# A change to a kernel

A Trainium2 kernel in Tile. Each change is traced through the code before it is run; then its result is given, and at the end why.

## The inputs

From the reference program:

~~~python
D_MODEL = 2048
BATCH = 1
SEQ = 256
DEPTH = 1
GLA_HEADS = 4
GLA_DK = D_MODEL // 8
GLA_DV = D_MODEL // 4
GLA_KEY = GLA_HEADS * GLA_DK
GLA_VAL = GLA_HEADS * GLA_DV
GLA_GATE_RANK = 16
GLA_TAU = 16.0
GLA_CHUNK = 64
HY_WIDTH = D_MODEL
HY_ORDER = 2
HY_SHORT = 3
HY_EMB = 33
HY_FILTER_HIDDEN = 64
HY_FAST_DECAY = 0.3
HY_SLOW_DECAY = 1.5
HY_DECAY_TARGET = 1e-2
HY_FILTER_OUT = HY_ORDER * 2 * HY_WIDTH
N_BRANCH = 2
D_FF = 4 * D_MODEL
LN_EPS = 1e-5
DEEPNORM_ALPHA = (2 * DEPTH) ** 0.25
DEEPNORM_BETA = (8 * DEPTH) ** -0.25
IN_SPLIT_SIZES = (GLA_KEY, GLA_KEY, GLA_VAL, GLA_VAL, GLA_GATE_RANK, GLA_GATE_RANK, 3 * HY_WIDTH, N_BRANCH * D_MODEL)
IN_WIDTH = sum(IN_SPLIT_SIZES)
kernel_name = 'hybrid_gla_hyena_deepnorm_block'
~~~

The reference program's inputs, by name, type and shape:

~~~text
x: float32 [1, 256, 2048]
w_in: float32 [1, 2048, 16416]
gla_wa2_f: float32 [1, 16, 1024]
gla_ba_f: float32 [1, 1024]
gla_wa2_b: float32 [1, 16, 1024]
gla_ba_b: float32 [1, 1024]
gla_norm_g: float32 [1, 2048]
w_gla_o: float32 [1, 2048, 2048]
hy_conv_w: float32 [1, 3, 6144]
hy_conv_b: float32 [1, 6144]
hy_w1: float32 [1, 33, 64]
hy_b1: float32 [1, 64]
hy_w2: float32 [1, 64, 64]
hy_b2: float32 [1, 64]
hy_w3: float32 [1, 64, 64]
hy_b3: float32 [1, 64]
hy_w4: float32 [1, 64, 8192]
hy_b4: float32 [1, 8192]
hy_freq: float32 [1, 64]
hy_skip: float32 [1, 2, 2048]
w_hy_o: float32 [1, 2048, 2048]
w_out: float32 [1, 2048, 2048]
ln1_g: float32 [1, 2048]
ln1_b: float32 [1, 2048]
w_ff1: float32 [1, 2048, 8192]
w_ff2: float32 [1, 8192, 2048]
ln2_g: float32 [1, 2048]
ln2_b: float32 [1, 2048]
~~~

## The kernel

This version passes the check below. Parts that the changes do not touch are left out, as marked.

~~~python
import math
from collections import deque
from contextlib import ExitStack, nullcontext
import concourse.bass as bass
import concourse.tile as tile
from concourse import mybir
from concourse._compat import with_exitstack
F32 = mybir.dt.float32
F32R = mybir.dt.float32r
I32 = mybir.dt.int32
AF = mybir.ActivationFunctionType
ALU = mybir.AluOpType
DRAM = bass.MemoryType.DRAM
P = 128
D = 2048
L = 256
NT = L // P
KT = D // P
HEADS = 4
D_FF = 4 * D
LN_EPS = 1e-5
ALPHA = 2.0 ** 0.25
# ... lines 23 to 28 stand in the diff
FF_PAIRS = W_OUT_END + LEAD
SLOTS = D_FF // P - LEAD
RUNS = ((0, 4, 1, 0), (4, 13, 0, 0), (13, 23, 1, 4), (23, 33, 0, 9), (33, 43, 1, 14), (43, 52, 0, 19), (52, SLOTS, 1, 24))
FORMED = dict(zip((5, 6, 8, 9, 10, 14, 15, 17, 19, 20, 24, 25, 27, 29, 30, 34, 35, 37, 39, 40, 44, 45, 47, 49, 50, 53, 54,
                   SLOTS + 1), range(LEAD // 2, D_FF // P // 2)))
OPENING = 5
PIECES = tuple((k, 1) for k in range(6)) + tuple((k, 2) for k in range(6, KT, 2))
TWO_PI = 2.0 * math.pi
RED_C1 = 6.28125
RED_C2 = float.fromhex("0x1.fb4p-10")
RED_C3 = TWO_PI - RED_C1 - RED_C2
MAGIC = 1.5 * 2.0 ** 23
PI_LO = 3.1415925
@with_exitstack
def block_kernel(
    ctx: ExitStack,
    tc: tile.TileContext,
    x: bass.AP,
    first: bass.AP,
    wblk: bass.AP,
    wa2: bass.AP,
# ... lines 50 to 67 left out
):
    nc = tc.nc
    MM = nc.tensor.matmul
    base = ctx.enter_context(tc.tile_pool(name="base", bufs=1))
    wp = ctx.enter_context(tc.tile_pool(name="wp", bufs=2))
    mmp = ctx.enter_context(tc.tile_pool(name="mmp", bufs=4, space=bass.MemoryType.PSUM))
    sdp = ctx.enter_context(tc.tile_pool(name="sdp", bufs=4, space=bass.MemoryType.PSUM))
    drp = ctx.enter_context(tc.tile_pool(name="drp", bufs=1, space=DRAM))
    def psum_main(name):
        return mmp.tile([P, 512], F32, tag="mm", name=name)
    def psum_side(name):
        return sdp.tile([P, 512], F32, tag="sd", name=name)
    def split_hi_lo(hi, lo, src):
        return (nc.scalar.copy(hi, src),
                nc.vector.tensor_tensor(lo, src, hi.bitcast(F32), op=ALU.subtract))
    nblk = wblk.shape[0]
    queue = deque()
    fetched = [0]
    stop_at, last_low = [W_OUT_END - 3], [None]
    def fetch():
        n = fetched[0]
        if n >= stop_at[0]:
            return
        fetched[0] = n + 1
        raw = wp.tile([P, D], F32, tag="raw", bufs=3, name=f"raw{n}")
        nc.sync.dma_start(raw, wblk[n])
        parts = []
        for h in range(2):
# ... lines 96 to 102 stand in the diff
    side = []
    clock = [0, 0]
    def later(d, fn):
        clock[1] += 1
        side.append((clock[0] + d, clock[1], fn))
    def pump():
        clock[0] += 1
        due = sorted((e for e in side if e[0] <= clock[0]), key=lambda e: e[:2])
        for e in due:
            side.remove(e)
        for e in due:
            e[2]()
    def drain():
        for e in sorted(side, key=lambda e: e[:2]):
            e[2]()
        side.clear()
    def next_block():
        fetch()
        return queue.popleft()
    FULL = slice(0, L)
    def channel_psum(name):
        return psum_main(name).rearrange("p (a b) -> p a b", a=2)
    def channel_products(ps, act, half, kts, ts=FULL, opens=True):
        hi, lo = half
        at = [(kt, slice(kt % 8 * P, (kt % 8 + 1) * P)) for kt in kts]
# ... lines 128 to 130 left out
        def low():
            for kt, js in at:
                MM(ps[:, 0, ts], lo[:, js], act[:, kt, 0, ts], start=False, stop=False)
        for part in (high, low) if kts[0] == 0 else (low, high):
# ... lines 135 to 139 left out
    def channel_sum(dst, ps, name, scale=1.0):
        low = base.tile([P, L], F32, tag="low", name=name)
        with tc.high_priority():
            nc.scalar.activation(low, ps[:, 1], AF.Copy, scale=scale)
            nc.vector.scalar_tensor_tensor(in_order(dst), by_parity(ps[:, 0]), scale, by_parity(low),
                                           op0=ALU.mult, op1=ALU.add)
    def channel_pair(act, name, dst, scale=1.0):
        for c in range(2):
            ps = channel_psum(f"{name}_{c}")
# ... lines 149 to 151 left out
            channel_sum(dst[:, c], ps, f"{name}_l{c}", scale)
# ... lines 153 to 160 left out
    def finish_block(ps, act, parts, n):
        for h in range(n):
            high_by_tokens(ps, act, parts[h], range(8 * h, 8 * h + 8), slice(P, L))
# ... lines 164 to 167 left out
    def token_half(pss, act, half, tbs, kt0, ends=(0, KT - 1), order=lambda ins: ins):
# ... lines 169 to 179 left out
    def token_products(pss, act, blocks, tbs, b0):
        for b, parts in enumerate(blocks):
            for h in range(2):
                token_half(pss, act, parts[h], tbs, (b0 + b) * 4 + h * 2)
    def token_group(act, name):
        pss = [psum_main(f"{name}_{tb}") for tb in range(NT)]
# ... lines 186 to 191 left out
    def rsqrt_eps(dst, src, scale, pool, name):
# ... lines 193 to 195 left out
        nc.scalar.activation(t, src, AF.Ln, scale=scale, bias=eps_sb)
        root = nc.scalar.activation(y, t, AF.Exp, scale=-0.5)
        nc.vector.tensor_scalar(v, src, scale, LN_EPS, op0=ALU.mult, op1=ALU.add)
        nc.vector.scalar_tensor_tensor(t, y, v, y, op0=ALU.mult, op1=ALU.mult)
        nc.vector.tensor_scalar(t, t, -0.5, 1.5, op0=ALU.mult, op1=ALU.add)
        nc.vector.tensor_tensor(dst, y, t, op=ALU.mult)
# ... lines 202 to 209 left out
    dfth = base.tile([P, 8, P], F32R, tag="dfth", name="dfth")
    dftl = base.tile([P, 8, P], F32R, tag="dftl", name="dftl")
    as_sb = base.tile([P, L], F32R, tag="as", name="as_sb")
    a_low = base.tile([P, L], F32, tag="low", name="a_low")
    a_sum = base.tile([P, 2, L], F32, tag="sum", name="a_sum")
# ... lines 215 to 221 left out
    open_ps += [psum_side(f"open{b}").rearrange("p (a b) -> p a b", a=2) for b in range(3, OPENING)]
    with tc.tile_pool(name="xp", bufs=1) as xp, tc.tile_pool(name="xq", bufs=1) as xq:
# ... lines 224 to 231 left out
                raw = wp.tile([P, D], F32, tag="raw", bufs=3, name=f"xw{k0}")
# ... lines 233 to 235 left out
        pw = psum_side("warm")
        for _ in range(2):
# ... lines 238 to 261 left out
        for k0, n in PIECES:
            raw = pieces[k0]
            kts = range(k0, k0 + n)
            split_hi_lo(xT[:, k0:k0 + n, 0], xT[:, k0:k0 + n, 1], raw[:, :, 0:L])
            w = raw[:, :, L:].rearrange("p k (b j) -> p k b j", b=OPENING)
            def split(hi, lo, w, first=0):
                nc.scalar.copy(hi, w)
                if first == 0:
                    low = hi[:, :, 0, 96:]
                    nc.vector.tensor_tensor(low, w[:, :, 0, 96:], low.bitcast(F32), op=ALU.subtract)
                bs = slice(1 - first, None)
                nc.vector.tensor_tensor(lo[:, :, bs], w[:, :, bs], hi[:, :, bs].bitcast(F32), op=ALU.subtract)
            if k0 == 0:
                hi, lo = places[0]
                for bs in (slice(0, 3), slice(3, OPENING)):
                    split(hi[:, :, bs], lo[:, :, bs], w[:, :, bs], bs.start and 1)
            elif k0 == 14:
                for i in range(n):
                    split(places[k0 + i][0], places[k0 + i][1], w[:, i:i + 1])
            else:
                split(places[k0][0], places[k0][1], w)
# ... lines 283 to 292 left out
    def mm3(ps, lh, ll, rh, rl, start, stop, hold=False):
        ins = MM(ps, lh, rl, start=start, stop=False)
        if hold:
            tc.keep_in_program_order(ins)
        MM(ps, lh, rh, start=False, stop=False)
        MM(ps, ll, rh, start=False, stop=stop)
    T_dram = {}
# ... lines 300 to 302 left out
    def filt_consts():
        raw = fp.tile([P, 8, P], F32, tag="w4", bufs=2, name="dftraw")
        nc.gpsimd.dma_start(raw, dft_in)
        split_hi_lo(dfth, dftl, raw)
        raw = fp.tile([P, 4, P], F32, tag="w4", bufs=2, name="eoraw")
        nc.gpsimd.dma_start(raw, eo_in)
        eoh, eol = (fp.tile([P, 4, P], F32R, tag=t, name=t) for t in ("eoh", "eol"))
        split_hi_lo(eoh, eol, raw)
# ... lines 311 to 314 left out
        nc.scalar.copy(ws, mw)
        nc.vector.tensor_tensor(ws[64:], mw[64:], ws[64:].bitcast(F32), op=ALU.subtract)
# ... lines 317 to 326 left out
    def filt_layer(l):
        def run():
            mw, mc, g = fst["mw"], fst["mc"], fst["g"]
            with tc.high_priority():
                gx = fp.tile([P, 512], F32R, tag="wb", name=f"gx{l}")
                gh, gl = gx[:, 0:L], gx[0:64, L:]
                nc.scalar.copy(gh, g)
                nc.vector.tensor_tensor(gl, g[0:64], gh[0:64].bitcast(F32), op=ALU.subtract)
                pm = psum_side(f"mlp{l}")
                MM(pm[:, 0:L], mw[:, l], gh, start=True, stop=False)
                MM(pm[:, 0:L], mw[0:64, l], gl, start=False, stop=True)
                a = fp.tile([P, L], F32, tag="sr", name=f"mlpa{l}")
                nc.vector.tensor_scalar(a, pm[:, 0:L], mc[:, l:l + 1], mc[:, 3:4], op0=ALU.add, op1=ALU.mult)
                n = fp.tile([P, L], F32, tag="ng", name=f"mlpn{l}")
                nc.vector.tensor_scalar(n, a, 1.0 / TWO_PI, MAGIC, op0=ALU.mult, op1=ALU.add)
                nc.vector.tensor_scalar(n, n, -MAGIC, None, op0=ALU.add)
                for cst in (RED_C1, RED_C2, RED_C3):
                    nc.vector.scalar_tensor_tensor(a, n, -cst, a, op0=ALU.mult, op1=ALU.add)
                nc.vector.tensor_scalar(a, a, PI_LO, -PI_LO, op0=ALU.min, op1=ALU.max)
                g2 = fp.tile([P, L], F32, tag="hx", bufs=2, name=f"mlpg{l}")
                nc.scalar.activation(g2, a, AF.Sin)
            fst["g"] = g2
        return run
    def filt_hidden():
# ... lines 351 to 354 left out
        nc.scalar.copy(l1, g)
# ... lines 356 to 360 left out
    def filt_time(c, o):
        def run():
            l1, l2 = fst["l"]
            if o == 0:
                dec = fp.tile([P, 4, CW], F32, tag="dec", name=f"dec{c}")
                nc.scalar.dma_start(dec, decay_in[:, :, c * CW:(c + 1) * CW])
                fst["dec"] = dec
            dec = fst["dec"]
            w4 = fp.tile([P, 2, 512], F32, tag="w4", bufs=2, name=f"w4_{c}{o}")
            nc.scalar.dma_start(w4, w4s[c * 2 + o])
            wa = fp.tile([P, 512], F32R, tag="wa", bufs=1, name=f"wa{c}{o}")
            wb = fp.tile([P, 512], F32R, tag="wb", bufs=1, name=f"wb{c}{o}")
            nc.scalar.copy(wa, w4[:, 0, :])
            nc.scalar.activation(wb, w4[:, 1, :], AF.Copy, scale=sgn_sb)
            nc.vector.tensor_tensor(wb, w4[:, 1, :], wb.bitcast(F32), op=ALU.subtract)
            pa = psum_side(f"ha{c}{o}")
            MM(pa, l1[:, 0:P], wa, start=True, stop=False)
            MM(pa, l2[:, 0:P], wb, start=False, stop=True)
            pb = psum_side(f"hb{c}{o}")
            MM(pb, l1[:, P:L], wa, start=True, stop=False)
            MM(pb, l2[:, P:L], wb, start=False, stop=True)
            h = fp.tile([P, 4, CW], F32, tag="h", name=f"h{c}{o}")
            pa, pb = (t.rearrange("p (d c) -> p d c", d=2) for t in (pa, pb))
            top, end = slice(0, 64), slice(64, P)
            nc.scalar.copy(h[top, 1:4:2], pa[top])
            nc.scalar.copy(h[end, 1:4:2], pa[end, ::-1])
            for r, src in ((0, top), (2, end)):
                for d, dst in enumerate((top, end)):
                    nc.scalar.copy(h[dst, r], pb[src, d])
            nc.vector.tensor_tensor(h, h, dec, op=ALU.mult)
            hx = fp.tile([P, 2, 4, CW], F32R, tag="hx", bufs=2, name=f"hx{c}{o}")
            split_hi_lo(hx[:, 0], hx[:, 1], h)
            fst[("h", c, o)] = hx
        return run
    def filt_freq(c, o):
        def run():
            hx = fst.pop(("h", c, o))
            eoh, eol = fst["eo"]
            top, end = slice(0, 64), slice(64, P)
            near, far = (psum_side(f"X{c}{o}{i}").rearrange("p (a c) -> p a c", a=2) for i in range(2))
            for ps, r0 in ((near, 0), (far, 2)):
                for i in range(2):
                    mm3(ps[:, i], eoh[:, r0 + i], eol[:, r0 + i], hx[:, 0, r0 + i], hx[:, 1, r0 + i], True, True)
            f = fp.tile([P, 2, CW], F32, tag="F", name=f"F{c}{o}")
            nc.scalar.copy(f, near)
            TT = nc.vector.tensor_tensor
            u = fp.tile([P, 4, CW], F32, tag="U", name=f"U{c}{o}")
            TT(u[:, 0:4:2], f, far, op=ALU.add)
            TT(u[:, 1], f[:, 0], far[:, 0], op=ALU.subtract)
            TT(u[top, 3], f[end, 1], far[end, 1], op=ALU.subtract)
            TT(u[end, 3], far[top, 1], f[top, 1], op=ALU.subtract)
            t = fp.tile([P, 2, 2, CW], F32, tag="T", bufs=2, name=f"T{c}{o}")
            TT(t[:, :, 0], u[:, 0:2], u[:, 2:4], op=ALU.add)
            TT(t[:, :, 1], u[:, 0:2], u[:, 2:4], op=ALU.subtract)
            g, half = divmod(c, 2)
            if half == 0:
                T_dram[(g, o)] = drp.tile([P, 2, 2, 2, CW], F32, tag=f"T{g}{o}", name=f"Td{g}{o}")
            td = T_dram[(g, o)].rearrange("(a k) r h s c -> r h k a (s c)", a=2)
            for ri in range(2):
                nc.gpsimd.dma_start(td[ri, half], t[ri * 64:ri * 64 + 64].rearrange("p a s c -> p a (s c)"))
        return run
    filt_consts()
    for l in range(3):
        later(1 + l, filt_layer(l))
    later(3, filt_hidden)
    for i in range(2 * NCH):
        c, o = divmod(i, 2)
        n = 4 + (i * 21) // 15
        later(n, filt_time(c, o))
        later(n + 2, filt_freq(c, o))
    pa = open_ps[0]
    nc.scalar.copy(a_low, pa[:, 1])
    nc.vector.tensor_tensor(in_order(a_sum[:, 0]), by_parity(pa[:, 0]), by_parity(a_low), op=ALU.add)
    nc.scalar.copy(as_sb, a_sum[:, 0])
    nc.vector.tensor_tensor(as_sb[64:96, :], a_sum[64:96, 0], as_sb[64:96, :].bitcast(F32), op=ALU.subtract)
# ... lines 436 to 441 left out
    for _ in range(2):
        fetch()
    for dst, nm, sc in ((q_sb, "q", 1.0 / 16.0), (k_sb, "k", 1.0)):
        for c2 in range(OPENING // 2 if nm == "q" else 0, 4):
            channel_pair(xT, f"{nm}{c2}", dst[:, 2 * c2:2 * c2 + 2, :], sc)
    g_sb = qp.tile([P, NT, D], F32, tag="G", name="g_sb")
    for g in range(4):
        ng = fp.tile([P, 512], F32, tag="ng", name=f"ng{g}")
        nc.scalar.dma_start(ng, norm_g[0:1, g * 512:(g + 1) * 512].broadcast_to([P, 512]))
        pss = token_group(xT, f"r{g}")
        for tb in range(NT):
# ... lines 453 to 463 left out
    tc.keep_in_program_order(nc.scalar.preload_act_table_set("natural_log_exp_and_others"))
# ... lines 465 to 468 left out
    def gla_gates(h):
        def run():
# ... lines 471 to 473 left out
            nc.scalar.copy(ws, wr)
            nc.vector.tensor_tensor(ws[32:64, :], wr[32:64, :], ws[32:64, :].bitcast(F32), op=ALU.subtract)
# ... lines 476 to 478 left out
            for d in range(2):
                nm = f"{h}{d}"
                pz = psum_side(f"z{nm}")
# ... lines 482 to 486 left out
                for c in range(2):
                    pzc = pz[:, c * L:(c + 1) * L]
                    bias = ba_sb[:, d, 2 * h + c:2 * h + c + 1]
                    nc.scalar.activation(a[:, c, :], pzc, AF.Abs, bias=bias)
                    nc.scalar.activation(m[:, c, :], pzc, AF.Relu, scale=-1.0 / TAU,
                                         bias=nba_sb[:, d, 2 * h + c:2 * h + c + 1])
                nc.scalar.activation(a, a, AF.Exp, scale=-1.0)
                nc.scalar.activation(a, a, AF.Ln, bias=ones_sb)
                nc.vector.scalar_tensor_tensor(m, a, -1.0 / TAU, m, op0=ALU.mult, op1=ALU.subtract)
# ... lines 496 to 515 left out
                for c in range(2):
                    t64 = slice(64 * inner, 64 * inner + 64)
                    nc.scalar.activation(e1[:, c, t64], b[:, c, t64], AF.Exp, bias=half[:, 1, c])
                for c in range(2):
                    for i in ((0, 1, 2) if d == 0 else (1, 2, 3)):
                        t64 = slice(64 * i, 64 * i + 64)
                        bias = half[:, 2, c] if i == outer else half[:, 0, c] if i == inner else total(i)[:, c]
                        nc.scalar.activation(e3[:, c, t64], b[:, c, t64], AF.Exp, scale=-1.0, bias=bias)
# ... lines 524 to 531 left out
                TT = nc.vector.tensor_tensor
                ends = slice(0, 3) if d == 0 else slice(1, 4)
                TT(kk[:, :, ends, :], k4[:, :, ends, :], e34[:, :, ends, :], op=ALU.mult)
                TT(kk[:, :, rest, :], k4[:, :, rest, :], e24[:, :, rest, :], op=ALU.mult)
                TT(ka, k4[:, :, end::2, :], e24[:, :, end::2, :], op=ALU.mult)
                def tot(chunk):
                    i = 64 * chunk + last
                    return e1[:, :, i:i + 1].broadcast_to([P, 2, 64])
                at = 0 if d == 0 else 2
                nxt = 3 - inner
                nc.scalar.copy(qx[:, :, at, :], q4[:, :, inner, :])
                TT(qx[:, :, 1, :], q4[:, :, nxt, :], tot(inner), op=ALU.mult)
                TT(qx[:, :, 2 - at, :], q4[:, :, rest, :], tot(nxt), op=ALU.mult)
                TT(qx[:, :, 2 - at, :], qx[:, :, 2 - at, :], tot(inner), op=ALU.mult)
                res.append((qi, kk, ka, qx))
            hst[h] = res
        return run
    def gla_scores(h):
        def run():
            (qf, kf, kaf, qxf), (qb, kb, kab, qxb) = hst.pop(h)
            st = gp.tile([P, NT, L], F32, tag="st", name=f"st{h}")
            for jb in range(NT):
                ps = psum_side(f"s{h}{jb}")
                lo, hi = 2 * jb, 2 * jb + 1
                far_keys, far_out, far_q = (kf, ps[:, 64:256], qxf) if jb == 0 else (kb, ps[:, 0:192], qxb)
                one_keys, one_out, one_q = (kb, ps[:, 0:64], qb[:, :, 0:64]) if jb == 0 else (kf, ps[:, 192:256], qf[:, :, 192:256])
                for dst, lf, rf in (
                    (one_out, lambda c: one_keys[:, c, lo:hi + 1, :], lambda c: one_q[:, c]),
                    (ps[0:64, 256:320], lambda c: kaf[:, c, jb, :], lambda c: qf[:, c, lo * 64:(lo + 1) * 64]),
                    (ps[64:128, 320:384], lambda c: kab[:, c, jb, :], lambda c: qb[:, c, hi * 64:(hi + 1) * 64]),
                    (far_out, lambda c: far_keys[:, c, lo:hi + 1, :], lambda c: far_q[:, c]),
                ):
                    for c in range(2):
                        MM(dst, lf(c), rf(c), start=(c == 0), stop=(c == 1))
                own = jb * P
                nc.scalar.copy(st[:, jb], ps[:, 0:L])
                nc.vector.copy_predicated(st[0:64, jb, own:own + 64], mask_sb[0:64, :], ps[0:64, 256:320])
                nc.vector.copy_predicated(st[64:128, jb, own + 64:own + P], mask_sb[64:128, :], ps[64:128, 320:384])
            sth = gp.tile([P, NT, L], F32R, tag="sth", name=f"sth{h}")
            stl = gp.tile([P, NT, L], F32R, tag="stl", name=f"stl{h}")
            split_hi_lo(*(a.rearrange("p j (t m) -> p j t m", t=NT) for a in (sth, stl)),
                        st.rearrange("p j (m t) -> p j t m", t=NT))
            hst[("st", h)] = (sth, stl)
        return run
    def gla_out(h):
        def run():
            sth, stl = hst.pop(("st", h))
            vh, vl = v_sb.pop(h)
            y = gp.tile([P, NT, 512], F32, tag="y", name=f"y{h}")
            for ib in range(NT):
                po = psum_side(f"o{h}{ib}")
                for jb in range(NT):
                    cs = slice(ib * P, (ib + 1) * P)
                    mm3(po, sth[:, jb, cs], stl[:, jb, cs], vh[:, jb], vl[:, jb], jb == 0, jb == 1)
                ss = gp.tile([P, 1], F32, tag="ss", bufs=2, name=f"ss{h}{ib}")
                rs = gp.tile([P, 1], F32, tag="rsd", bufs=2, name=f"rs{h}{ib}")
                nc.scalar.activation(y[:, ib, :], po, AF.Square, accum_out=ss)
                hst["root"] = rsqrt_eps(rs, ss, 1.0 / 512.0, gp, f"rq{h}{ib}")
                nc.vector.scalar_tensor_tensor(
                    y[:, ib, :], po, rs, g_sb[:, ib, h * 512:(h + 1) * 512], op0=ALU.mult, op1=ALU.mult)
            for k2 in range(2):
                pt = psum_side(f"yt{h}{k2}")
                for kk in range(2):
                    for ib in range(NT):
                        kt = 2 * k2 + kk
                        nc.tensor.transpose(
                            pt[:, kk * L + ib * P:kk * L + (ib + 1) * P],
                            y[:, ib, kt * P:(kt + 1) * P], ident)
                s = slice(4 * h + 2 * k2, 4 * h + 2 * k2 + 2)
                split_hi_lo(yT[:, s, 0], yT[:, s, 1], pt.rearrange("p (a b) -> p a b", a=2))
        return run
    for h in range(HEADS):
        later(6 * h + GLA_LAG, gla_gates(h))
        later(6 * h + 4 + GLA_LAG, gla_scores(h))
        later(6 * h + 7 + GLA_LAG, gla_out(h))
    for h in range(HEADS):
        v2 = yT[:, 4 * h:4 * h + 4].rearrange("p k i l -> p (k i l)").rearrange("p (i t d) -> p i t d", i=2, t=NT)
        vh, vl = v2[:, 0], v2[:, 1]
        pss = token_group(xT, f"v{h}")
# ... lines 611 to 614 left out
        with tc.high_priority():
            for tb in range(NT):
                split_hi_lo(mixed[:, 0, tb], mixed[:, 1, tb], pss[tb])
# ... lines 618 to 625 left out
    for g in range(4):
        pss = token_group(xT, f"g1_{g}")
        mg = m_group(g)
        with tc.high_priority():
            nc.scalar.copy(mg[:, 0], pss[0])
            nc.vector.tensor_copy(mg[:, 1], pss[1])
    drain()
    gstk.close()
    with tc.issue_after(hst["root"].ins):
        for g in range(4):
            mg = m_group(g)
            nc.scalar.activation(mg, mg, AF.Sigmoid)
    hstk = ExitStack()
    hp = hstk.enter_context(tc.tile_pool(name="hp", bufs=1))
    cst = {}
    yh_dram = {}
    conv_sb = qp.tile([P, 4, 2 * 512], F32, tag="G", name="conv_sb")
    taps = conv_sb[:, 0:2].rearrange("p a b -> p (a b)").rearrange("p (a b) -> p a b", a=4)
    shifted = (conv_sb[:, 2:4].rearrange("p a (t d) -> p (a t) d", t=NT),
               hp.tile([P, 2 * NT, 512], F32, tag="shift", name="shift"))
# ... lines 646 to 750 stand in the diff
            for cc in range(2):
                for tb in range(NT):
                    nc.tensor.transpose(pt[:, cc * L + tb * P:cc * L + (tb + 1) * P], zf[:, tb, cc * P:(cc + 1) * P], ident)
            pt = pt.rearrange("p (a b) -> p a b", a=2)
            if c >= NCH - 2:
                split_hi_lo(yhT[:, 2 * c:2 * c + 2, 0], yhT[:, 2 * c:2 * c + 2, 1], pt)
                return
            yo = base.tile([P, 2, L], F32, tag="sum", name=f"yo{c}")
            nc.scalar.copy(yo, pt)
            def keep():
# ... lines 761 to 791 stand in the diff
            yr = hp.tile([P, 2, L], F32, tag=("v", "x1")[c % 2], name=f"yr{c}")
            nc.gpsimd.dma_start(yr, yh_dram[c])
            later(2, lambda: tc.keep_in_program_order(
                split_hi_lo(yhT[:, 2 * c:2 * c + 2, 0], yhT[:, 2 * c:2 * c + 2, 1], yr)[0]))
        return run
    for c in range(NCH - 2):
        later(1 + 2 * c, reload(c))
    g2_sb = qp.tile([P, 4, NT, 512], F32, tag="G", name="g2_sb")
    for g in range(4):
# ... lines 801 to 806 stand in the diff
        def run():
            mg = m_group(g)
            for k2 in range(2):
                pt = psum_side(f"mt{g}{k2}")
                for kk in range(2):
                    for tb in range(NT):
                        kt = 2 * k2 + kk
                        nc.tensor.transpose(
                            pt[:, kk * L + tb * P:kk * L + (tb + 1) * P],
                            mg[:, tb, kt * P:(kt + 1) * P], ident)
                s = slice(4 * g + 2 * k2, 4 * g + 2 * k2 + 2)
                split_hi_lo(mT[:, s, 0], mT[:, s, 1], pt.rearrange("p (a b) -> p a b", a=2))
        return run
    for g in range(4):
        pss = token_group(yhT, f"ho{g}")
        mg = m_group(g)
        for tb in range(NT):
            gt = g2_sb[:, g, tb]
            nc.vector.tensor_tensor(gt, gt, pss[tb], op=ALU.mult)
            nc.vector.tensor_tensor(mg[:, tb], mg[:, tb], gt, op=ALU.add)
        later(1, merged(g))
# ... lines 828 to 834 left out
    def load_rows(i0):
        rows = zr[:, 2:4]
        for i in range(2):
            nc.scalar.dma_start(rows[:, i, :], ln_rows[i0 + i:i0 + i + 1, :].broadcast_to([P, D]))
        return rows
    tc.keep_in_program_order(nc.scalar.preload_act_table_set("natural_log_exp_and_others"))
    def resident_pieces(parts, order=lambda ins: ins):
        for part in parts:
            n = fetched[0]
            fetched[0] = n + 1
            raw = wp.tile([P, D], F32, tag="raw", bufs=3, name=f"raw{n}")
            nc.sync.dma_start(raw, wblk[n])
            for h, (hi, lo) in enumerate(part):
                order(split_hi_lo(hi, lo, raw[:, h * 1024:(h + 1) * 1024])[1])
# ... lines 849 to 865 left out
    def norm_chunk(z, rows, tb, at, n, rs, nb):
# ... lines 867 to 870 left out
        scaled[tb] = nc.scalar.activation(zc, zc, AF.Identity, scale=rs, bias=nb)
# ... lines 872 to 874 left out
    def column_half(pss, act, half, ch, tbs, kt0, ends=(0, KT - 1), order=lambda ins: ins):
        hi, lo = half
        for j in range(2):
            kt = kt0 + j
            cs = slice(j * 512 + ch * 256, j * 512 + ch * 256 + 256)
# ... lines 880 to 886 left out
    def column_products(pss, act, blocks, tbs, b0):
        for ch in range(2):
            for b, parts in enumerate(blocks):
# ... lines 890 to 895 left out
    turn_b, turn_i = dfth, dftl
    for i, t in ((0, turn_b), (1, turn_i)):
        raw = ep.tile([P, 1024], F32, tag="wx", name=f"turn{i}")[:, 0:512].rearrange("p (a b) -> p a b", b=P)
        nc.scalar.dma_start(raw, ln_turn[i])
        nc.scalar.copy(t[:, 0:4], raw)
        if i == 0:
            nc.vector.tensor_tensor(t[32:64, 0:4], raw[32:64], t[32:64, 0:4].bitcast(F32), op=ALU.subtract)
    def add_mix(ps, tb, at, n):
        zc = z1[:, tb, at:at + n]
        nc.vector.scalar_tensor_tensor(zc, zc, ALPHA, ps, op0=ALU.mult, op1=ALU.add)
# ... lines 906 to 908 left out
        pss = token_group(mT, f"wo{g}")
        for tb in range(NT):
            add_mix(pss[tb], tb, g * 512, 512)
    x0 = tuple(ep.tile([P, D], F32R, tag=t, name=t) for t in ("xh", "xl"))
    parts = resident([x0] + halves(ep, "f", "wr1"))
    pss = [[psum_main(f"wo3_{tb}{ch}") for ch in range(2)] for tb in range(NT)]
# ... lines 915 to 918 left out
    for tb in range(NT):
# ... lines 920 to 927 left out
        for i, (dst, src) in enumerate(lows):
            if i == 3:
                with tc.issue_after(rooted[1].ins):
                    nc.scalar.copy(dst[0], src)
            with tc.issue_after((gathered if i < 2 else shifted)[1].ins):
                nc.vector.tensor_tensor(dst[1], src, dst[0].bitcast(F32), op=ALU.subtract)
        def turn(at, n):
            pt = psum_side(f"ht{tb}_{at}")
# ... lines 936 to 942 left out
            dst = [hT[:, k0:k0 + n // P, i, tb * P:(tb + 1) * P] for i in range(2)]
            src = pt[:, 0:n].rearrange("p (a b) -> p a b", b=P)
            if tb == 0 and at:
                if at < 1536:
                    nc.scalar.copy(dst[0], src)
                lows.append((dst, src))
            else:
                turned[tb] = split_hi_lo(dst[0], dst[1], src)
        for at, n in CHUNKS[:2 - 2 * tb]:
            zc = z1[:, tb, at:at + n]
            nc.vector.scalar_tensor_tensor(zc, zc, means[tb], rows1[:, 0, at:at + n], op0=ALU.subtract, op1=ALU.mult)
        for at, n in CHUNKS:
            norm_chunk(z1, rows1, tb, at, n, rs, nb)
            turn(at, n)
    def begin_three():
        blocks = [queue.popleft(), [], []]
        hx, lx = (ep.tile([P, D], F32R, tag=t, name=f"{t}_f") for t in ("xh", "xl"))
        at = 0
        for b in (1, 2):
            n = fetched[0]
            fetched[0] = n + 1
            raw = wp.tile([P, D], F32, tag="raw", bufs=3, name=f"raw{n}")
            nc.sync.dma_start(raw, wblk[n])
            for h in range(2):
                src = raw[:, h * 1024:(h + 1) * 1024]
                if b + h == 2:
                    hi, lo = hx[:, at:at + 1024], lx[:, at:at + 1024]
                    at += 1024
                    with tc.issue_after(scaled[0].ins):
                        nc.scalar.copy(hi, src)
                    with tc.issue_after(turned[1][1].ins):
                        nc.vector.tensor_tensor(lo, src, hi.bitcast(F32), op=ALU.subtract)
                elif b == 1:
                    hi, lo = weight_half(n, h)
                    split_hi_lo(hi, lo, src)
                else:
                    hi, lo = n, src
                blocks[b].append((hi, lo))
        begun = [(channel_psum(f"f0_{b // 2}_{b % 2}"), parts, 1 if b == 2 else 2) for b, parts in enumerate(blocks)]
        for at, size in CHUNKS:
            for ps, parts, n in begun:
                if at // P < 8 * n:
                    high_by_tokens(ps, hT, parts[at // 1024], range(at // P, (at + size) // P), slice(0, P))
        n, src = blocks[2][1]
        blocks[2][1] = weight_half(n, 1)
        split_hi_lo(*blocks[2][1], src)
# ... lines 989 to 993 left out
    def fa_slot(i):
        if fa[1] is None:
# ... lines 996 to 1002 left out
            ring[m] = wp.tile([P, D], F32, tag="raw", bufs=3, name=f"ring{m}")
        return ring[m]
    quad_tiles = [base.tile([P, 8, P], F32, tag=t, name=t + "_fr") for t in ("dfth", "dftl")]
    quad_tiles = [t[:, i:i + 4] for i in (0, 4) for t in quad_tiles]
    quad_tiles += [base.tile([P, 4, P], F32, tag="sum", name="sum_fr")]
# ... lines 1008 to 1010 left out
    def pin(ins):
        return tc.keep_in_program_order(ins) if pinned[0] else ins
    def VT(dst, a, b, op):
        return pin(nc.vector.tensor_tensor(dst, a, b, op=op))
    def cast(hi, src):
        return pin(nc.scalar.copy(hi, src))
    def rest(lo, src, hi):
        return VT(lo, src, hi.bitcast(F32), ALU.subtract)
    def quad_sum(i, c, ps, name):
        low = base.tile([P, L], F32, tag="low", name=name)
        dst = quads(i)[:, 2 * c:2 * c + 2][:, ::-1]
        halves = [a.rearrange("p (t j) -> p t j", j=P) for a in (ps[:, 0], low)]
        with tc.high_priority():
            cast(low, ps[:, 1])
            return VT(dst, halves[0], halves[1], ALU.add)
# ... lines 1026 to 1029 left out
    def forms(n):
        q, slot, plain = quads(n), fa_slot(n % 8), n >= SLOTS // 2
# ... lines 1032 to 1037 left out
        VT(t[:, 0:2], q[:, 0:1].broadcast_to([P, 2, P]), q[:, 1:3][:, ::-1], ALU.subtract)
        VT(q[:, 0], q[:, 1], t[:, 0], ALU.subtract)
        VT(t[:, 2], q[:, 3], q[:, 0], ALU.subtract)
        for part, c in ((q, slice(0, 4)), (t, slice(4, 7))):
            cast(hi[:, c], part)
            rest(lo[:, c], part, hi[:, c])
    class Rest:
        def __getitem__(self, at):
            _, kt, part, ts = at
# ... lines 1047 to 1052 left out
    def plain_split(p):
        raw, n = ring_tile(p), FF_PAIRS + 2 * p
# ... lines 1055 to 1057 left out
        at = slice(0, 1024), slice(1024, 1536)
        low = lo, hi[:, 1536:2048]
        for c in at:
            cast(hi[:, c], raw[:, c])
        for c, dst in zip(at, low):
# ... lines 1063 to 1089 left out
    def half_split(p, h):
        hi, lo = weight_half(FF_PAIRS + 1 + 2 * p, h)
        src = block_raw[p % 2][:, h * 1024:(h + 1) * 1024]
# ... lines 1093 to 1126 left out
    def form_products(pss, p, which, ks):
        begin, end, _, pair = run_of(p)
        slot = fa_slot((pair + p - begin) % 8)
# ... lines 1130 to 1151 left out
    def join_sums(g):
        def TT(dst, a, b, op):
            VT(dst, a, b, op)
# ... lines 1155 to 1168 left out
        pss = [psum_side(f"w{j}") if j not in (2, 3, 4) else psum_main(f"w{j}") for j in range(7)]
# ... lines 1170 to 1220 left out
    def sum_ff(ps, tb, at, n, order=lambda ins: ins):
        zc = z1[:, tb, at:at + n]
        order(nc.vector.tensor_tensor(zc, zc, ps, op=ALU.add))
    def add_ff(ps, tb, at, n, last=False, order=lambda ins: ins, summed=False):
# ... lines 1225 to 1244 left out
        pss = [psum_main(f"w2_3{g}_{tb}") for tb in range(NT)]
# ... lines 1246 to 1257 left out
    unit = base.tile([P, 8, P], F32R, tag="dfth", name="unit")[:, 0]
    nc.scalar.copy(unit, ident)
    left = [psum_main(f"w2_32_{tb}") for tb in range(NT)]
    keep = tc.keep_in_program_order
    def quarters(*tiles):
        at = [t[:, k:k + 1024] for t in tiles for k in range(0, t.shape[1], 1024)]
# ... lines 1264 to 1269 left out
    for tb in range(NT):
# ... lines 1271 to 1273 left out
    for tb in range(NT):
# ... lines 1275 to 1279 left out
    def store(tb, at, n, queue=nc.sync):
        queue.dma_start(out.rearrange("(p a) d -> a p d", p=P)[tb, :, at:at + n], z1[:, tb, at:at + n])
    ps = psum_main("w2_33_0")
# ... lines 1283 to 1288 left out
    pss = [psum_main(f"w2_33_1{ch}") for ch in range(2)]
# ... lines 1290 to 1292 left out
    for at, zc, wg, wb in chunks[:2]:
        nc.vector.scalar_tensor_tensor(zc, zc, means[0], wg, op0=ALU.subtract, op1=ALU.mult)
    for at, zc, wg, wb in chunks[2:]:
# ... lines 1296 to 1301 left out
    for at, zc, wg, wb in chunks[:2]:
        keep(nc.vector.scalar_tensor_tensor(zc, zc, rs, wb, op0=ALU.mult, op1=ALU.add))
        store(0, at, 512)
    add_ff(left[1], 1, 1024, 512, order=keep)
    for at, zc, wg, wb in chunks[2:]:
        keep(nc.vector.tensor_tensor(zc, zc, wg, op=ALU.mult))
# ... lines 1308 to 1313 left out
    for at, n in CENTRED[:3]:
# ... lines 1315 to 1334 left out
    for at, n in CENTRED[:3]:
# ... lines 1336 to 1338 left out
    for at, n in CENTRED:
# ... lines 1340 to 1343 left out
def _layout(a):
# ... lines 1345 to 1428 left out
    for r, taps in rows.items():
# ... lines 1430 to 1432 left out
    times = np.concatenate([4 * m + 1, 4 * m + 3, 4 * m, 4 * m + 2])
# ... lines 1434 to 1473 left out
~~~

## The check

Each version is built for the chip and then run in the instruction-level simulator with its race detector on. The run must end, and the outputs must be finite and agree with the reference within bounds. A version can fail by a data race, a semaphore race, a deadlock, NaN or inf, wrong values, a read of memory that it has not written, or a refusal by the build. The simulator fills memory that was never written with NaN and refuses most reads of bytes that still belong to an earlier tile. Tile gives a tile its slot at its first write; tiles of one tag take their slots in the order in which the code first writes them, while other ready work may be reordered; a deadlock over slots is found when the kernel is built.

## Change 1, to the kernel above

~~~diff
--- before.py
+++ after.py
@@ -23,6 +23,7 @@
 TAU = 16.0
 NCH = 8
 GLA_LAG = 3
+PACE = 1.75
 CW = D // NCH
 W_OUT_END = 177
 LEAD = 8
@@ -96,7 +97,26 @@
             hi, lo = weight_half(n, h)
             last_low[0] = split_hi_lo(hi, lo, raw[:, h * 1024:(h + 1) * 1024])[1]
             parts.append((hi, lo))
+            if paced[0]:
+                tc.keep_in_program_order(last_low[0])
+                fill()
         queue.append(parts)
+    paced, tick, budget, filling = [False], [0], [0.0], []
+    def work(at, cost, fn):
+        clock[1] += 1
+        filling.append((at, clock[1], cost, fn))
+    def on_time(at, cost, fn):
+        work(at, cost, lambda: tc.keep_in_program_order(fn()))
+    def fill(every=False):
+        tick[0] += 1
+        budget[0] = min(budget[0], PACE / 2) + PACE
+        while filling:
+            e = min(filling, key=lambda e: e[:2])
+            if not every and (e[0] > tick[0] or e[2] > budget[0]):
+                break
+            filling.remove(e)
+            budget[0] -= e[2]
+            e[3]()
     def weight_half(n, h):
         return (wp.tile([P, D // 2], F32R, tag="whi", bufs=3, name=f"whi{n}_{h}"),
                 wp.tile([P, D // 2], F32R, tag="wlo", bufs=3, name=f"wlo{n}_{h}"))
@@ -646,105 +666,104 @@
     def load_taps(i):
         return nc.sync.dma_start(conv_sb[:, 0:2].rearrange("p a b -> p (a b)"),
                                  conv_rows[i:i + 1, :].broadcast_to([P, 2048]))
-    def short_conv(pss, i, tag, name):
-        y = hp.tile([P, NT, 512], F32, tag=tag, name=name)
+    TT = nc.vector.tensor_tensor
+    def short_conv(at, pss, i, tag, name):
         past, ahead = shifted[i % 2][:, 0:NT], shifted[i % 2][:, NT:]
-        for j, dst in ((1, y), (0, past), (2, ahead)):
+        def place():
+            cst[tag, i // 3] = hp.tile([P, NT, 512], F32, tag=tag, name=name)
+        def tap(j, tb):
+            y = cst[tag, i // 3]
+            return TT((past, y, ahead)[j][:, tb], pss[tb], taps[:, j], op=ALU.mult)
+        def bias():
+            y = cst[tag, i // 3]
+            return TT(y, y, taps[:, 3:4].broadcast_to([P, NT, 512]), op=ALU.add)
+        def shift():
+            y = cst[tag, i // 3]
+            for dst, src in (
+                (y[:, 1], past[:, 0]),
+                (y[1:P, 0], past[0:P - 1, 1]),
+                (y[:, 0], ahead[:, 1]),
+                (y[0:P - 1, 1], ahead[1:P, 0]),
+            ):
+                nc.gpsimd.dma_start(dst, src, accum_op=ALU.add)
+            if i + 1 < 12:
+                tc.keep_in_program_order(load_taps(i + 1))
+        work(at, 0.0, place)
+        for j in (1, 0, 2):
             for tb in range(NT):
-                nc.vector.tensor_tensor(dst[:, tb], pss[tb], taps[:, j], op=ALU.mult)
+                on_time(at, 0.68, lambda j=j, tb=tb: tap(j, tb))
             if j == 1:
-                nc.vector.tensor_tensor(y, y, taps[:, 3:4].broadcast_to([P, NT, 512]), op=ALU.add)
-        for dst, src in (
-            (y[:, 1], past[:, 0]),
-            (y[1:P, 0], past[0:P - 1, 1]),
-            (y[:, 0], ahead[:, 1]),
-            (y[0:P - 1, 1], ahead[1:P, 0]),
-        ):
-            nc.gpsimd.dma_start(dst, src, accum_op=ALU.add)
-        if i + 1 < 12:
-            later(3, lambda: tc.keep_in_program_order(load_taps(i + 1)))
-        return y
-    def split_input(s, o, src):
-        z = tuple(hp.tile([P, NT, 512], F32R, tag=t, name=f"{t}{s}{o}") for t in ("zh", "zl"))
-        cst[("z", s, o)] = z
-        return split_hi_lo(z[0], z[1], src)
-    def hy_v(s):
-        return lambda: tc.keep_in_program_order(split_input(s, 0, cst.pop(("v", s)))[0])
-    def hy_load(s, o):
-        def run():
-            t = hp.tile([P, 2, 1024], F32, tag="Tl", name=f"Tl{s}{o}")
-            nc.gpsimd.dma_start(t, T_dram[(s, o)].rearrange("p r h s c -> p r (h s c)"))
-            cst[("T", s, o)] = t
-        return run
+                on_time(at, 1.2, bias)
+        work(at, 0.0, shift)
     def halves_of(ap):
         return ap.rearrange("p (h c) -> p h c", h=2)
+    def hy_load(s, o):
+        t = hp.tile([P, 2, 1024], F32, tag="Tl", name=f"Tl{s}{o}")
+        nc.gpsimd.dma_start(t, T_dram[(s, o)].rearrange("p r h s c -> p r (h s c)"))
+        cst[("T", s, o)] = t
+    def hy_input(s, o):
+        src = cst.pop(("v", s)) if o == 0 else cst[("x1", s)]
+        z = tuple(hp.tile([P, NT, 512], F32R, tag=t, name=f"{t}{s}{o}") for t in ("zh", "zl"))
+        cst[("z", s, o)] = z + (src,)
+        tc.keep_in_program_order(nc.scalar.copy(z[0], src))
+    def hy_low(s, o):
+        zh, zl, src = cst[("z", s, o)]
+        return TT(zl, src, zh.bitcast(F32), op=ALU.subtract)
     def hy_fwd(s, o):
-        def run():
-            zh, zl = cst.pop(("z", s, o))
-            x = hp.tile([P, 2, 2, 2, CW], F32, tag="X", name=f"X{s}{o}")
-            b = hp.tile([P, 2, 1024], F32, tag="pb", name=f"pb{s}{o}")
+        zh, zl, _ = cst.pop(("z", s, o))
+        x = hp.tile([P, 2, 2, 2, CW], F32, tag="X", name=f"X{s}{o}")
+        b = hp.tile([P, 2, 1024], F32, tag="pb", name=f"pb{s}{o}")
+        odds = []
+        for ri in range(2):
+            even, odd = psum_side(f"Ze{s}{o}{ri}"), psum_side(f"Zo{s}{o}{ri}")
+            for ps, i in ((even, 0), (odd, 1)):
+                mm3(ps, dfth[:, 2 * i + ri], dftl[:, 2 * i + ri], zh[:, i], zl[:, i], True, True, hold=True)
+            nc.scalar.copy(b[:, ri, 0:512], even)
+            odds.append(odd)
+        cst[("X", s, o)] = (x, b, odds)
+    def hy_sum(s, o, ri, k):
+        x, b, odds = cst[("X", s, o)]
+        return TT(x[:, ri, :, k], halves_of(b[:, ri, 0:512]), halves_of(odds[ri]), op=(ALU.add, ALU.subtract)[k])
+    def hy_mul(s, o, ri, k):
+        x, b, _ = cst[("X", s, o)]
+        t = cst[("T", s, o)]
+        x = x.rearrange("p r h k c -> p r (h k c)")
+        if ri == 0:
+            if k == 0:
+                cst[("a", s, o)] = hp.tile([P, 2, 1024], F32, tag="pa", name=f"pa{s}{o}")
+            b = cst[("a", s, o)]
+        else:
+            x = x[:, ::-1]
+        return TT(b[:, k], x[:, k], t[:, ri], op=ALU.mult)
+    def hy_join(s, o, k):
+        a, b = cst[("a", s, o)], cst[("X", s, o)][1]
+        return TT(a[:, k], a[:, k], b[:, k], op=(ALU.subtract, ALU.add)[k])
+    def hy_fold(s, o, k):
+        y = cst[("a", s, o)].rearrange("p r (h k c) -> p (r h) k c", h=2, k=2)
+        if k == 0:
+            cst[("W", s, o)] = hp.tile([P, 2, 4, CW], F32, tag="X", name=f"W{s}{o}")
+        w = cst[("W", s, o)]
+        return TT(w[:, k], y[:, :, 0], y[:, :, 1], op=(ALU.add, ALU.subtract)[k])
+    def hy_split(s, o, k):
+        w = cst[("W", s, o)].rearrange("p i (r h) c -> p (i r) (h c)", r=2)
+        if k == 0:
+            cst[("Y", s, o)] = tuple(hp.tile([P, 4, 512], F32R, tag=t, name=f"{n}{s}{o}")
+                                     for t, n in (("pb", "Yh"), ("pa", "Yl")))
+        yh, yl = cst[("Y", s, o)]
+        i = slice(2 * k, 2 * k + 2)
+        nc.scalar.copy(yh[:, i], w[:, i])
+        return TT(yl[:, i], w[:, i], yh[:, i].bitcast(F32), op=ALU.subtract)
+    def hy_inv(s, o):
+        yh, yl = cst.pop(("Y", s, o))
+        for i in range(2):
+            py = psum_side(f"yp{s}{o}{i}")
             for ri in range(2):
-                even, odd = psum_side(f"Ze{s}{o}{ri}"), psum_side(f"Zo{s}{o}{ri}")
-                for ps, i in ((even, 0), (odd, 1)):
-                    mm3(ps, dfth[:, 2 * i + ri], dftl[:, 2 * i + ri], zh[:, i], zl[:, i], True, True, hold=True)
-                e = b[:, ri, 0:512]
-                nc.scalar.copy(e, even)
-                for k, op in enumerate((ALU.add, ALU.subtract)):
-                    nc.vector.tensor_tensor(x[:, ri, :, k], halves_of(e), halves_of(odd), op=op)
-            cst[("X", s, o)] = (x, b)
-        return run
-    def hy_mul(s, o, ri):
-        def run():
-            x, b = cst[("X", s, o)]
-            t = cst[("T", s, o)]
-            x = x.rearrange("p r h k c -> p r (h k c)")
-            if ri == 0:
-                b, x = hp.tile([P, 2, 1024], F32, tag="pa", name=f"pa{s}{o}"), x
-                cst[("a", s, o)] = b
-            else:
-                x = x[:, ::-1]
-            for k in range(2):
-                nc.vector.tensor_tensor(b[:, k], x[:, k], t[:, ri], op=ALU.mult)
-        return run
-    def hy_join(s, o):
-        def run():
-            a, b = cst[("a", s, o)], cst.pop(("X", s, o))[1]
-            TT = nc.vector.tensor_tensor
-            TT(a[:, 0], a[:, 0], b[:, 0], op=ALU.subtract)
-            TT(a[:, 1], a[:, 1], b[:, 1], op=ALU.add)
-        return run
-    def hy_fold(s, o):
-        def run():
-            y = cst.pop(("a", s, o)).rearrange("p r (h k c) -> p (r h) k c", h=2, k=2)
-            w = hp.tile([P, 2, 4, CW], F32, tag="X", name=f"W{s}{o}")
-            for i, op in enumerate((ALU.add, ALU.subtract)):
-                nc.vector.tensor_tensor(w[:, i], y[:, :, 0], y[:, :, 1], op=op)
-            cst[("W", s, o)] = w
-        return run
-    def hy_split(s, o):
-        def run():
-            w = cst.pop(("W", s, o)).rearrange("p i (r h) c -> p (i r) (h c)", r=2)
-            yh, yl = (hp.tile([P, 4, 512], F32R, tag=t, name=f"{n}{s}{o}") for t, n in (("pb", "Yh"), ("pa", "Yl")))
-            for i in (slice(0, 2), slice(2, 4)):
-                split_hi_lo(yh[:, i], yl[:, i], w[:, i])
-            cst[("Y", s, o)] = (yh, yl)
-        return run
-    def hy_inv(s, o):
-        def run():
-            yh, yl = cst.pop(("Y", s, o))
-            g = cst.pop((("x1", "x2")[o], s))
-            for i in range(2):
-                py = psum_side(f"yp{s}{o}{i}")
-                for ri in range(2):
-                    k = 2 * i + ri
-                    mm3(py, dfth[:, 4 + k], dftl[:, 4 + k], yh[:, k], yl[:, k], ri == 0, ri == 1)
-                nc.vector.tensor_tensor(g[:, i], py, g[:, i], op=ALU.mult)
-            if o == 0:
-                split_input(s, 1, g)
-            else:
-                for i in range(2):
-                    later(1 + (2 - s // 3) * i, hy_turn(2 * s + i, g[:, :, i * CW:(i + 1) * CW]))
-        return run
+                k = 2 * i + ri
+                mm3(py, dfth[:, 4 + k], dftl[:, 4 + k], yh[:, k], yl[:, k], ri == 0, ri == 1)
+            cst[("py", s, o, i)] = py
+    def hy_gate(s, o, i):
+        g = cst[(("x1", "x2")[o], s)]
+        return TT(g[:, i], cst.pop(("py", s, o, i)), g[:, i], op=ALU.mult)
     def hy_turn(c, zf):
         def run():
             pt = psum_side(f"yT{c}")
@@ -761,31 +780,54 @@
                 yd = drp.tile([P, 2, L], F32, tag=f"yd{c}", name=f"yd{c}")
                 nc.gpsimd.dma_start(yd, yo)
                 yh_dram[c] = yd
-            later(1, keep)
+            work(tick[0] + 2, 0.0, keep)
         return run
     go_done = [0]
-    def gla_o_group():
+    def gla_o_group(at):
         g = go_done[0]
         go_done[0] += 1
         pss = token_group(yT, f"go{g}")
         mg = m_group(g)
         for tb in range(NT):
-            nc.vector.tensor_tensor(mg[:, tb], mg[:, tb], pss[tb], op=ALU.mult)
+            on_time(at, 0.68, lambda tb=tb: TT(mg[:, tb], mg[:, tb], pss[tb], op=ALU.mult))
+    PLAN = (
+        dict(load=3, input=6, low=7, fwd=7.5, sum=11, mul=12, join=15, fold=16, split=17.5, inv=18, gate=22),
+        dict(load=16.5, input=22.5, low=23, fwd=23.5, sum=26.5, mul=28, join=30.5, fold=35, split=36.5, inv=37,
+             gate=41, turn=43),
+    )
+    def unit_steps(at, s):
+        for o, plan in enumerate(PLAN):
+            t = {k: at + v for k, v in plan.items()}
+            work(t["load"], 0.0, lambda o=o: hy_load(s, o))
+            work(t["input"], 0.0, lambda o=o: hy_input(s, o))
+            on_time(t["low"], 1.2, lambda o=o: hy_low(s, o))
+            work(t["fwd"], 0.0, lambda o=o: hy_fwd(s, o))
+            for ri in range(2):
+                for k in range(2):
+                    on_time(t["sum"], 0.68, lambda o=o, ri=ri, k=k: hy_sum(s, o, ri, k))
+            for ri in range(2):
+                for k in range(2):
+                    on_time(t["mul"], 1.2, lambda o=o, ri=ri, k=k: hy_mul(s, o, ri, k))
+            for step, fn in (("join", hy_join), ("fold", hy_fold), ("split", hy_split)):
+                for k in range(2):
+                    on_time(t[step], 1.2, lambda o=o, k=k, fn=fn: fn(s, o, k))
+            work(t["inv"], 0.0, lambda o=o: hy_inv(s, o))
+            for i in range(2):
+                on_time(t["gate"], 0.68, lambda o=o, i=i: hy_gate(s, o, i))
+            if o:
+                for i in range(2):
+                    work(t["turn"] + 2 * i, 0.0, lambda i=i: hy_turn(
+                        2 * s + i, cst[("x2", s)][:, :, i * CW:(i + 1) * CW])())
     load_taps(0)
+    paced[0] = True
     for s in range(NCH // 2):
-        for k, n in enumerate(("v", "x1", "x2")):
+        for n, (k, d) in {"v": (0, 0), "x1": (1, 8), "x2": (2, 18.5)}.items():
             pss = token_group(xT, f"u{n}{s}")
-            cst[(n, s)] = short_conv(pss, 3 * s + k, n, f"c{n}{s}")
             if k == 0:
-                later(9, hy_v(s))
-                times = (5, 10, 10, 11, 12, 13, 14, 15), (13, 17, 18, 19, 21, 22, 23, 25)
-                if s == NCH // 2 - 1:
-                    times = times[0], (13, 17, 18, 18, 19, 20, 21, 22)
-                for o, ds in enumerate(times):
-                    steps = (hy_load, hy_fwd, lambda s, o: hy_mul(s, o, 0), lambda s, o: hy_mul(s, o, 1), hy_join, hy_fold, hy_split, hy_inv)
-                    for d, step in zip(ds, steps):
-                        later(d, step(s, o))
-        gla_o_group()
+                t0 = tick[0]
+                unit_steps(t0, s)
+            short_conv(t0 + d, pss, 3 * s + k, n, f"c{n}{s}")
+        gla_o_group(t0 + 24)
     yhT = act_tile(base, "yT", "yh")
     def reload(c):
         def run():
@@ -801,6 +843,8 @@
         pss = token_group(xT, f"g2_{g}")
         for tb in range(NT):
             nc.scalar.activation(g2_sb[:, g, tb], pss[tb], AF.Sigmoid)
+    fill(every=True)
+    paced[0] = False
     drain()
     mT = act_tile(base, "xT", "mT")
     def merged(g):
~~~

### Trace

1. The diff, hunk by hunk.
   - `PACE = 1.75` is added.
   - `fetch` pins each weight low (tag `wlo`, 3 slots) and calls `fill()`, twice per block. `work`, `on_time` and `fill` form a list ordered by `(at, seq)` with a budget.
   - `short_conv` becomes listed steps: tile `v`/`x1`/`x2`, taps from `mm` PSUM, bias, accumulate DMAs, next `load_taps`.
   - The hyena steps are cut finer. Tags `Tl`, `zh`, `zl`, `X`, `pb`, `pa` and `sd` PSUM are kept, and `odds` now stay in PSUM until `hy_sum`.
   - `keep` goes through `work`; `gla_o_group` multiplies later; `PLAN` and `unit_steps` give the times.
   - After the `g2` groups come `fill(every=True)` and `paced[0] = False`.

2. Names and closures. `paced`, `tick` and `budget` are bound just below `fetch`, before the printed calls that run it. `cst[tag, i // 3]` with `i = 3*s+k` is the key `(tag, s)` that `hy_input`, `hy_gate` and the turn read. Loop variables are bound by `o=o, ri=ri, k=k, i=i, j=j, tb=tb`, and `pss`, `mg` and `s` live in their own call. Every function given to `on_time` returns its instruction. Names are sound.

3. Ticks. `token_products` uses `(b0 + b) * 4 + h * 2`, so a block carries 4 of 16 kt. A group takes 4 blocks, 8 ticks. A unit is x1 at ticks 1..8 after `t0`, x2 at 9..16, go at 17..24, the next v at 25..32. The next `t0` is 32 later.

4. SBUF lifetimes by `at`.
   - `X` is written at sum 11, last read at mul 12, and W takes it at 16; W is read at split 17.5, and the next X is written at 26.5.
   - `pb` is read by join 15, then Yh at 17.5, read by inv 18, next at 23.5. `pa` is read by fold 16, then Yl at 17.5.
   - In the second pass W comes at 35, split at 36.5, inv at 37; the next unit's fwd is at 39.5.
   - `Tl`: mul 12 precedes load 16.5, and mul 28 precedes load 35.
   - `v`: low 7 precedes the next place at 32. `x1`: low 23 precedes 40. `x2`: turns 43 and 45 precede 50.5.
   
   Each reader is listed ahead of the next owner.

5. Values. Is x1 gated before it becomes the second input? Gate is 22, input 22.5. Is `b[:, ri, 0:512]` read before `hy_mul` overwrites `pb`? All sums are listed at 11, muls at 12. `hy_sum` has one SBUF and one PSUM input, which the Trainium skill's PSUM page allows VectorE (at most one tensor input from PSUM). The arithmetic equals the removed blocks.

6. Taps. `load_taps(i + 1)` is in `shift`, listed at the same `at` after the taps of i and before those of i+1 (0, 8, 18.5, 32). `shifted[i % 2]` returns only two convolutions later, with its DMAs already traced.

7. `sd` PSUM, 4 slots. The previous unit's inv leaves two `py` tiles until gate 41, and the next fwd at 39.5 wants four more. Can Zo of ri=1 find a slot? Ze is freed by its scalar copy, which waits on no later vector work, leaving 2 py + 2 odds = 4. Were an allocation to wait for py, the pinned gate stands before the sums and needs only the inverse matmuls and x2. No cycle.

8. Pinned lows against `mm` PSUM, 4 slots, two per group. Two blocks are prefetched, so fetch n precedes the matmuls of block n-2. Low (n, half 1) takes the `wlo` slot of block n-1 half 0. When n-1 opens group g, that matmul needs the PSUM of group g-2. The pinned taps of g-2 must therefore be traced before tick 8 of group g-1, since the low is pinned ahead of that tick's `fill`. Is a tap late, closing a cycle? The budget decides: `min(budget, 0.875) + 1.75`.

9. Steady unit by hand, carry 0.875.
   - t1: 2.625, two taps and bias, left 0.065. t2: two taps. t3: last two taps of v. Deadline 7, met.
   - t4: both folds of the previous unit, left 0.195. t5, t6: splits, then inv and input. t7: low. t8: fwd.
   - t9: x1 two taps and bias. t10: two. t11: last two and a gate, left 0.165. Deadline 15, met.
   - t12: gate, turn, one sum, left 0.555. t13: three sums, 0.265. t14: mul, 0.815. t15: two muls, 0.165. t16: mul, 0.715. t17: two joins, 0.065. t18: fold, 0.615. t19: fold, 1.165, under the 1.2 of a split. t20: 2.625, two splits, 0.225, inv.
   - t21: 1.975, two x2 taps, 0.615. t22: 2.365, bias and a tap, 0.485. t23: 2.235, three taps, 0.195. All six are out at tick 23, the last allowed.
   - t24: both gates. t25: low, fwd, one go multiply. t26: the second; deadline 31, met. t27, t28: sums and a mul; t29, t30: muls; t31, t32: joins, leaving 1.325, capped to 0.875.
   
   The state repeats. Unit 0 has less to do. The margin at tick 23 is thin but present.

10. Do the pinned vector steps themselves wait on a later low? Taps need their own group's matmuls, whose lows are all earlier. Sums need `mm3` from `zh`, `zl`, `dfth` and `dftl`, and the scalar copy of Ze into `pb`. Gates need the inverse matmuls and the accumulate DMAs. None reaches forward.

11. `keep` and tag `sum`. Turn 0 runs at t12 and lists `keep` at 14; turn 1, at 13, is traced first. So `yo1` is written in the code before the DMA that reads `yo0`. Is `yo0` lost? A slot is released only after all accessors, so the copy of `yo1` waits for that DMA. The DMA needs only `yo0` and is unpinned, so no cycle forms.

12. Tail. For s=3, tag `G` passes from `conv_sb` to `g2_sb`; the last taps are out at t23, while the first Sigmoid is traced at t32. `yh_dram[4]` and `[5]` come from unit 2's turns, within unit 3's first 20 ticks, before any reload is listed. Reload in tag `x1` starts after low at t25, if the unseen pump runs once a block. The c=6,7 turns at 43 and 45 fall inside the `g2` ticks, which reach 56, ahead of `fill(every=True)` and the `ho` groups. Closed on the printed lines.

13. Weighing. Lifetimes, names and values hold. The riskiest new access is the x2 taps reading `mm` PSUM behind pinned weight lows; the `fill` at tick 23 issues the last of them before tick 24's low is pinned. Left-out pump and token lines leave some doubt, and a failure there would be a slot deadlock. The forecast is a pass.

Verdict before the run: it passes the check (chance of passing: 77 in 100).

### Result

The version passed the check.

## Why change 1 passed

A near version deadlocked:

~~~text
DeadlockException: Deadlock detected!
Tile uv1_0_4928 (needed by I-4958, InstMatmult from kernel.py::197) is waiting for a slot of tag 'mm' of pool 'mmp' (bufs=4); all of that tag's slots are held by go0_0_4744, go0_1_4745, ux20_0_4593, ux20_1_4594.
Tile Tl10_5487 (needed by I-5488, InstDMACopy from kernel.py::694) is waiting for a slot of tag 'Tl' of pool 'hp' (bufs=1); all of that tag's slots are held by Tl01_4898.
Tile raw85_5026 (needed by I-5027, InstDMACopy from kernel.py::94) is waiting for a slot of tag 'raw' of pool 'wp' (bufs=3); all of that tag's slots are held by raw82_4885, raw83_4930, raw84_4982.
[cut]
~~~

From that version to this one (the hunks that bear on the fault; 2 others are left out):

~~~diff
--- before.py
+++ after.py
@@ -808,17 +816,16 @@
                 on_time(t["gate"], 0.68, lambda o=o, i=i: hy_gate(s, o, i))
             if o:
-                g = cst[("x2", s)]
                 for i in range(2):
-                    work(t["turn"] + 2 * i, 0.0, hy_turn(2 * s + i, g[:, :, i * CW:(i + 1) * CW]))
+                    work(t["turn"] + 2 * i, 0.0, lambda i=i: hy_turn(
+                        2 * s + i, cst[("x2", s)][:, :, i * CW:(i + 1) * CW])())
     load_taps(0)
     paced[0] = True
     for s in range(NCH // 2):
-        t0 = None
         for n, (k, d) in {"v": (0, 0), "x1": (1, 8), "x2": (2, 18.5)}.items():
             pss = token_group(xT, f"u{n}{s}")
-            if t0 is None:
+            if k == 0:
                 t0 = tick[0]
-            cst[(n, s)] = short_conv(t0 + d, pss, 3 * s + k, n, f"c{n}{s}")
-        unit_steps(t0, s)
+                unit_steps(t0, s)
+            short_conv(t0 + d, pss, 3 * s + k, n, f"c{n}{s}")
         gla_o_group(t0 + 24)
     yhT = act_tile(base, "yT", "yh")
~~~

The tightest place is the x2 taps. Each group takes two of the four `mm` slots, and `tc.keep_in_program_order(last_low[0])` pins a weight low ahead of each `fill()`. By the trace's count, the x2 taps must be issued by tick `t0`+23; the low pinned at 24 needs matmuls that wait for those slots.

Here `unit_steps(t0, s)` is listed at k == 0, so first-pass work is spread from `t0` onward. The budget recount issues the last x2 tap at tick 23.

The near version listed `unit_steps` after all three convolutions, at tick 16. The late steps sort ahead of the taps at 18.5. Steps up to fold cost 13.52 and the splits 2.4, against 1.75 per tick. The recount puts the `Tl01` load at tick 24 and the first x2 tap at 26.

The message agrees: `Tl01_4898` was traced just before `uv1_0_4928`, and the taps sort after that load. `uv1_0` finds the tag held by `ux20_0`, `ux20_1`, `go0_0` and `go0_1`. The `raw85` wait is likely the same cycle seen from the weights. The deciding rule comes from the code plus Tile's in-order slots, and the message confirms it. The near version gives no program, so nothing reaches a chip; this version on a chip: not run.

The trace in hindsight. The forecast was right. Step 8 found the deciding constraint and step 9 met it: three taps at t23 leave 0.195, and the low at t24 comes after. The recount gives the same numbers. Step 12 rested on a guess about a left-out line ("if the unseen pump runs once a block"), and step 3 took the block loop from partly printed code. The pass settles the simulator's view of the PSUM turnover, the `sum` tag order in step 11 and the tail in step 12. The near deadlock shows that step 8's doubt was a real risk.

To carry over. When paced work is released by a budget between pinned instructions, check when each step enters the list as well as its due time: overdue steps sort first and can push PSUM readers past the pinned instruction that needs their slots freed.
